# A change to a kernel

A Trainium2 kernel in raw Bass. Each change is traced through the code before it is run; then its result is given, and at the end why.

## The inputs

From the reference program:

~~~python
D_MODEL = 1024
BATCH = 1
SEQ = 256
DEPTH = 1
GRID_W = 64
CTX_LEN = 256
N_HEADS = 16
Q_RANK = 256
KV_RANK = 128
NOPE_DIM = 64
ROPE_DIM = 32
V_DIM = 64
ROPE_THETA = 10000.0
Q_BLOCK = 128
ATTN_SCALE = (NOPE_DIM + ROPE_DIM) ** -0.5
CONV_CH = D_MODEL
CONV_WIDTH = 31
CONV_HALF = CONV_WIDTH // 2
P_HEADS = 8
N_KEYS = 128
N_EXPERTS = N_KEYS * N_KEYS
P_DK = 256
P_TOPK = 16
P_CHUNK = 128
EPS = 1e-6
OFF_Q = 0
OFF_KV = Q_RANK
OFF_CONV = Q_RANK + KV_RANK + ROPE_DIM
OFF_GATE = OFF_CONV + 2 * CONV_CH
N_IN = OFF_GATE + 2 * D_MODEL
CHUNK = 64
QBLOCK = 128
SB_HEADS = 8
SB_HEAD_DIM = 64
SB_WIDTH = SB_HEADS * SB_HEAD_DIM
HG_HEADS = 8
HG_KDIM = 64
HG_VDIM = 64
HG_WIDTH = HG_HEADS * HG_KDIM
HG_VWIDTH = HG_HEADS * HG_VDIM
N_BRANCHES = 2
N_GROUPS = 4
EXPERTS_PER_GROUP = 4
N_EXPERTS_2 = N_GROUPS * EXPERTS_PER_GROUP
TOP_K_INNER = 2
D_EXPERT = 512
IN_COLS = 3 * SB_WIDTH + 2 * HG_WIDTH + 2 * HG_VWIDTH + N_BRANCHES * D_MODEL
_drawn_inputs = setup_inputs
def setup_inputs(seed=0):
    out = dict(first_inputs(seed))
    for name, value in second_inputs(seed + 1).items():
        if name != "x":
            out[name + "_2"] = value
    return out
def setup_inputs(seed=0):
    import zlib
    import numpy as np
    out = dict(_drawn_inputs(seed))
    spreads = {}
    factors = {'q_norm_g': 8.0,
     'kv_norm_g': 3.707,
     'conv_b': 2.738,
     'conv_ln_g': 2.699,
     'conv_ln_b': 5.574,
     'ln1_g_2': 3.234,
     'hg_norm_g_2': 15.208,
     'hg_lb_logits_2': 6.24,
     'b_router_expert_2': 59.312,
     'final_g_2': 7.487,
     'ln2_g_2': 8.0,
     'b_router_group_2': 8.0}
    for name, (base, spread) in spreads.items():
        noise = np.random.default_rng([zlib.crc32(name.encode()), seed]).standard_normal(out[name].shape)
        drawn = base * np.exp(spread * noise) if base else spread * noise
        out[name] = __import__('jax').numpy.asarray(drawn.astype(out[name].dtype))
    for name, factor in factors.items():
        out[name] = (out[name] * factor).astype(out[name].dtype)
    return out
~~~

## The kernel

This version passes the check below. Parts that the changes do not touch are left out, as marked.

~~~python
from contextlib import ExitStack
import numpy as np
# ... lines 3 to 8 stand in the diff
AX = mybir.AxisListType
P = 128
D = 1024
T = 256
TT = T // P
K = D // P
EPS = 1e-6
SLOT = 4096
RING = 3
GRID_W = 64
HEADS, NOPE, ROPE, VD = 16, 64, 32, 64
Q_RANK, KV_RANK = 256, 128
ATTN_SCALE = (NOPE + ROPE) ** -0.5
TAPS = 31
HALF = TAPS // 2
PH, TOPK, NKEYS = 8, 16, 128
SBH, SBD = 8, 64
# ... lines 26 to 31 stand in the diff
_at = 0
for _name, _n in (("b_mod", 48), ("norm1_g", K), ("norm2_g", K), ("q_g", 2), ("kv_g", 1),
                  ("conv_b", K), ("ln_g", K), ("ln_b", K), ("final_g", K), ("ln1_g", K),
                  ("hg_g", 4), ("lb0", 4), ("lb1", 4), ("ln2_g", K), ("final_g2", K)):
    VEC[_name] = (_at, _n)
    _at += _n
NVEC = _at
STREAM, BLOCKS = {}, 0
for _name, _n in (("mod1", 4), ("w_in", 5), ("gate_mod2", 12), ("w_uq", 1), ("w_ukv", 1),
                  ("merge", 4), ("w_out", 2), ("w_pq", 4), ("keys", 1), ("peer", 64),
                  ("w_in2", 11), ("branch2", 2), ("w_out2", 2), ("moe", 48)):
    STREAM[_name] = BLOCKS
# ... lines 44 to 63 left out
def tile_plan():
    readers, first = [], {}
    def add(name, n, reader):
        first[name] = len(readers)
        readers.extend([reader] * n)
# ... lines 69 to 93 left out
    for kind, n in second_order():
        add(f"{kind}{n}", 1, "act" if kind == "p" else "dve")
    add("hglev", 8 * 4 + 2, "dve")
    add("osb", 4, "act")
    add("ohg", 4, "act")
# ... lines 99 to 105 stand in the diff
    order = attention_order()
    with ExitStack() as ctx:
        def sb(name, shape, dt=F32):
            return ctx.enter_context(nc.sbuf_tensor(name, shape, dt))
        def sem(name):
            return ctx.enter_context(nc.semaphore(name))
        ring = [sb(f"ring{i}", [P, SLOT]) for i in range(RING)]
        xT = sb("xT", [P, K, T])
        hT = sb("hT", [P, K, T])
# ... lines 115 to 126 left out
        psD = [ctx.enter_context(nc.psum_tensor(f"psD{i}", [P, 512], F32)) for i in range(4)]
        psY = ctx.enter_context(nc.psum_tensor("psY", [P, 2048], F32))
        ident, ones, iota = cst[:, 0:128], cst[:, 128:256], cst[:, 256:384]
# ... lines 130 to 133 left out
        def ar(at, *shape):
            n = int(np.prod(shape))
            v = arena[:, at:at + n]
            if len(shape) == 2:
                v = v.rearrange("p (a b) -> p a b", a=shape[0])
            if len(shape) == 3:
                v = v.rearrange("p (a b c) -> p a b c", a=shape[0], b=shape[1])
            return v
# ... lines 142 to 180 left out
        tri_lt, tri_gt, blk64 = cst2[:, 0, :], cst2[:, 1, :], cst2[:, 2, :]
        reset = ar(1280, 1024)
        sq2 = ar(2304, K, T)
        qs, ks, vs = ar(4352, 4, T), ar(5376, 4, T), ar(6400, TT, 512)
        qh, fh, kh = ar(7424, 4, T), ar(8448, 4, T), ar(9472, 4, T)
        lf, cum = ar(10496, 4, T), ar(11520, 4, T)
        ih, gh = ar(12544, TT, 512), ar(13568, 4, T)
        gates2 = ar(14592, 16, T)
        ysb, ohg = ar(18688, 4, T), ar(19712, 4, T)
        Xl = ar(20736, 2, 4, T)
        El, Dl = ar(22784, 4, T), ar(23808, 4, T)
        Sc = ar(24832, SBH, 3 * P)
        sbz = ar(20736, 2, 5, 3 * P)
# ... lines 194 to 207 stand in the diff
        w_used = sem("w_used")
        in_c, in_x, in_ctx, in_small = sem("in_c"), sem("in_x"), sem("in_ctx"), sem("in_small")
        in_cst2, in_router = sem("in_cst2"), sem("in_router")
        tile_ready = sem("tile_ready")
        tile_free = {"act": sem("tile_free_act"), "dve": sem("tile_free_dve")}
        stat_ready, stat_used = sem("stat_ready"), sem("stat_used")
        sq_ready, inv_ready, rstd_ready = sem("sq_ready"), sem("inv_ready"), sem("rstd_ready")
        dve_step, act_step, pool_step = sem("dve_step"), sem("act_step"), sem("pool_step")
# ... lines 216 to 219 left out
        h_ready = sem("h_ready")
# ... lines 221 to 231 left out
        x_ready = sem("x_ready")
# ... lines 233 to 236 left out
        y_zero = sem("y_zero")
        u_done, gelu_done, wgt_done, v_done = sem("u_done"), sem("gelu_done"), sem("wgt_done"), sem("v_done")
        blk2 = {n: sem("r2_" + n) for n in ("qks", "vs", "qh", "sig", "ih", "gh", "gates")}
        f_ready, lf_ready, hgsum_ready = sem("f_ready"), sem("lf_ready"), sem("hgsum_ready")
        lb_exp, lb_ready = sem("lb_exp"), sem("lb_ready")
        dl_ready, el_ready, xl_ready = sem("dl_ready"), sem("el_ready"), sem("xl_ready")
# ... lines 243 to 251 stand in the diff
        PEER0, MOE0 = STREAM["peer"], STREAM["moe"]
        @block.sync
        def _(sp):
            def load(idx, src, n=SLOT):
                if idx >= RING:
                    sp.wait_ge(w_used, idx - RING + 1)
                sp.dma_start(ring[idx % RING][:, 0:n], src).then_inc(w_loaded[idx % RING], 16)
            for i in range(4):
                load(STREAM["mod1"] + i, w["w_mod"][i])
            for i in range(5):
                load(STREAM["w_in"] + i, w["w_in"][i])
# ... lines 263 to 275 left out
            with sp.Fori(0, 21) as it:
                for j in range(RING):
                    sp.wait_ge(w_used, it * RING + (PEER0 + j - RING + 1))
                    slot = (PEER0 + j) % RING
                    sp.dma_start(ring[slot][:], w["tables"][bass.ds(it * RING + j, 1)]
                                 .rearrange("a p n -> (a p) n")).then_inc(w_loaded[slot], 16)
            load(PEER0 + 63, w["tables"][63])
            for i in range(11):
                load(STREAM["w_in2"] + i, w["w_in2"][i])
            load(STREAM["branch2"], w["w_bsb"])
# ... lines 286 to 297 stand in the diff
        @block.tensor
        def _(pe):
            def use(idx):
                pe.wait_ge(w_loaded[idx % RING], 16 * (idx // RING + 1))
                return ring[idx % RING]
            def tile(n):
                if n >= 4:
                    who = readers[n - 4]
                    pe.wait_ge(tile_free[who], readers[:n - 3].count(who))
                return psD[n % 4]
            def group(dst, pairs, frees=0):
                for i, (a, b) in enumerate(pairs):
                    last = nc.tensor.matmul(dst, a, b, start=(i == 0), stop=(i == len(pairs) - 1))
                    if i == 0 and frees:
                        last.then_inc(w_used, frees)
                return last
            def stat(name, lhs, parts, n=T, frees=0):
                i = STATS.index(name)
                if i >= 2:
                    pe.wait_ge(stat_used, i - 1)
                group(aux(i % 2)[:, 0:n], [(lhs, x) for x in parts], frees).then_inc(stat_ready, 1)
            def chunks(a):
                return [a[:, k, :] for k in range(a.shape[1])]
# ... lines 321 to 325 left out
            def modulation(b, idx, frees):
# ... lines 327 to 330 left out
                for k in range(K):
# ... lines 332 to 334 left out
                    if k == 0 and frees:
                        last.then_inc(w_used, frees)
                last.then_inc(mparts_ready, 1)
            def modulation_sums(n, b):
# ... lines 339 to 344 left out
                last.then_inc(tile_ready, 1)
            def proj(wt, f, src, cols=512, parts=K, at=0):
                return [(wt[:, k * cols + at + f * P:k * cols + at + (f + 1) * P], src[:, k, :]) for k in range(parts)]
            def pair(n, wt, f, src, frees=0):
                ps = tile(n)
                group(ps[:, 0:T], proj(wt, f, src), frees)
                group(ps[:, T:2 * T], proj(wt, f + 1, src)).then_inc(tile_ready, 1)
# ... lines 352 to 360 left out
            pe.wait_ge(h_ready, 1)
# ... lines 362 to 385 left out
            for m in range(8):
                ps = tile(TILE["q"] + m)
                group(ps[:, 0:T], proj(wt, 2 * m, cqn, 2048, 2), 1 if m == 0 else 0)
                group(ps[:, T:2 * T], proj(wt, 2 * m + 1, cqn, 2048, 2)).then_inc(tile_ready, 1)
            wt = use(STREAM["w_ukv"])
            pe.wait_ge(qkv_norm_ready, 3)
            for h in range(HEADS):
                ps = tile(TILE["k"] + h)
                group(ps[0:NOPE, :], [(wt[:, h * NOPE:(h + 1) * NOPE], ckvn)]).then_inc(tile_ready, 1)
            for n in range(8):
                ps = tile(TILE["v"] + n)
                group(ps[:, :], [(ckvn[:, (n // 2) * P:(n // 2 + 1) * P],
                                  wt[:, D + (n % 2) * 512:D + (n % 2 + 1) * 512])]).then_inc(tile_ready, 1)
# ... lines 399 to 406 left out
            for kind, n in order:
# ... lines 408 to 419 left out
                else:
                    ps = tile(ATT[kind, n])
                    pe.wait_ge(pt_copied, 2 * n + 2)
                    lo = VD * (n % 2)
# ... lines 424 to 503 left out
            pe.wait_ge(h_ready, 3)
# ... lines 505 to 507 left out
            def by_token(n, wt, t, frees):
                ps = tile(n)
                group(ps[:, :], [(hT[:, k, t * P:(t + 1) * P], wt[:, k * 512:(k + 1) * 512]) for k in range(K)],
                      frees).then_inc(tile_ready, 1)
# ... lines 512 to 516 left out
            for kind, n in second_order():
# ... lines 518 to 524 left out
                elif kind == "z":
                    lo, hp = SBD * (n % 2), n // 2
                    ps = tile(i)
                    group(ps[:, 0:T], [(ks[lo:lo + SBD, hp, 0:P], qs[lo:lo + SBD, hp, :])])
                    group(ps[:, T:3 * P], [(ks[lo:lo + SBD, hp, P:T], qs[lo:lo + SBD, hp, P:T])]).then_inc(tile_ready, 1)
                else:
# ... lines 531 to 535 left out
                    nc.tensor.matmul(ps[:, T:3 * P], tri_gt, nk[:, T:3 * P], start=True,
                                     stop=True).then_inc(tile_ready, 1)
            at = TILE["hglev"]
            for level in range(8):
# ... lines 540 to 544 left out
                for i in range(4):
                    ps = tile(at)
                    at += 1
                    for j in range(4):
                        lo, hp, st = 64 * (i % 2), 2 * (i // 2) + j // 2, j % 2
# ... lines 550 to 553 left out
                    last.then_inc(tile_ready, 1)
            pe.wait_ge(xl_ready, 8)
            for half in range(2):
                ps = tile(at)
                at += 1
                for j in range(4):
                    hp, lo = j, 64 * half
                    last = nc.tensor.matmul(ps[:, j * P:(j + 1) * P], Xl[lo:lo + 64, 0, hp, 0:P],
                                            Xl[lo:lo + 64, 0, hp, P:T], start=True, stop=True)
                last.then_inc(tile_ready, 1)
            def values(n, v, s, hp):
                ps = tile(n)
                for j in range(2):
                    h, lo = 2 * hp + j, 64 * j
# ... lines 568 to 571 left out
                last.then_inc(tile_ready, 1)
# ... lines 573 to 576 left out
            pe.wait_ge(tile_free["dve"], readers[:TILE["hglev"] + 34].count("dve"))
# ... lines 578 to 580 left out
            for i in range(2):
                stat(f"hg{i}", blk64, [sq2[:, 2 * i:2 * i + 2, :].rearrange("p a t -> p (a t)")], 2 * T)
            pe.wait_ge(osb_ready, 4)
            pe.wait_ge(ohg_ready, 1)
            wa, wc = use(STREAM["branch2"]), use(STREAM["branch2"] + 1)
            for m in range(8):
                ps = tile(TILE["merge2"] + m)
                group(ps[:, 0:T], proj(wa, m, ysb, D, 4), 1 if m == 0 else 0)
                group(ps[:, T:2 * T], proj(wc, m, ohg, D, 4)).then_inc(tile_ready, 1)
            pe.wait_ge(merged_ready, 16)
            for m in range(4):
                wt = use(STREAM["w_out2"] + m // 2)
                pair(TILE["out2"] + m, wt, 2 * (m % 2), merged2, {0: 2, 2: 1}.get(m, 0))
            pe.wait_ge(sq_ready, 10)
            stat("x3", ones, chunks(sq2))
            pe.wait_ge(h_ready, 4)
            pe.wait_ge(in_router, 32)
            ps = tile(TILE["router"])
            for t in range(TT):
# ... lines 600 to 636 stand in the diff
        def _(act):
            step = [0]
            def seq(ins):
                step[0] += 1
                ins.then_inc(act_step, 1)
                act.wait_ge(act_step, step[0])
            def fn(dst, src, f, **kw):
                return nc.scalar.activation(dst, src, f, **kw)
            def flat(a):
                return a.rearrange("p a t -> p (a t)")
            def take(n):
                act.wait_ge(tile_ready, n + 1)
                return psD[n % 4]
            act.dma_start(cT[:].rearrange("p a b -> p (a b)"), w["cT"]).then_inc(in_c, 16)
            act.dma_start(xT[:].rearrange("p a b -> p (a b)"), w["xT"]).then_inc(in_x, 16)
            act.dma_start(flat(ctxT), w["ctxT"]).then_inc(in_ctx, 16)
# ... lines 653 to 656 left out
            fn(cS[:], cT[:], ACT.Silu).then_inc(c_silu, 1)
            def square(dst, src):
                return fn(dst, src, ACT.Square).then_inc(sq_ready, 1)
# ... lines 660 to 670 left out
            def modulation_parts(b):
                act.wait_ge(mparts_ready, b + 1)
                fn(mparts[:, b % 2, :], aux(2 + b % 2), ACT.Copy).then_inc(mparts_copied, 1)
            def modulation_out(n, b):
                ps = take(n)
                fn(flat(mod[:, 4 * b:4 * b + 8, :]), ps[:, 0:16], ACT.Copy).then_inc(tile_free["act"], 1)
# ... lines 677 to 681 left out
            fn(flat(cq), ps[:, :], ACT.Copy).then_inc(tile_free["act"], 1)
            for i in range(2):
# ... lines 684 to 686 left out
                fn(krope[64:hi, i * T:(i + 1) * T], ps[64:hi, T:2 * T], ACT.Copy).then_inc(tile_free["act"], 1)
# ... lines 688 to 699 left out
            for i in range(4):
                for m, n in ((2 * i, f"gate{i}"), (2 * i + 1, f"gate{i}b")):
                    ps = take(TILE[n])
                    fn(flat(gates[:, 2 * m:2 * m + 2, :]), ps[:, :], ACT.Sigmoid).then_inc(tile_free["act"], 1)
# ... lines 704 to 708 left out
            for h in range(HEADS):
                ps = take(TILE["k"] + h)
                fn(kT[0:NOPE, h, :], ps[0:NOPE, :], ACT.Copy).then_inc(tile_free["act"], 1)
            act.wait_ge(tile_free["act"], readers[:TILE["k"] + HEADS].count("act"))
            act.sem_inc(k_ready, HEADS)
            for n in range(8):
                ps = take(TILE["v"] + n)
                fn(V[:, n // 2, (n % 2) * 512:(n % 2 + 1) * 512], ps[:, :], ACT.Copy).then_inc(tile_free["act"], 1)
            act.wait_ge(tile_free["act"], readers[:TILE["v"] + 8].count("act"))
            act.sem_inc(v_ready, 8)
# ... lines 719 to 726 left out
            def turned(n):
                act.wait_ge(pt_ready, n + 1)
                h, t = divmod(n, TT)
                if h >= 2:
                    act.wait_ge(tile_ready, ATT["O", h - 2] + 1)
                fn(PT[:, h % 2, :, t * P:(t + 1) * P], aux(2 + n % 2).rearrange("p (j q) -> p j q", j=4),
                   ACT.Copy).then_inc(pt_copied, 1)
# ... lines 734 to 749 left out
            for m in range(8):
                ps = take(TILE["pq"] + m)
                fn(flat(qpT[:, 2 * m:2 * m + 2, :]), ps[:, :], ACT.Copy).then_inc(tile_free["act"], 1)
            act.wait_ge(tile_free["act"], readers[:TILE["pq"] + 8].count("act"))
            act.sem_inc(qp_ready, 8)
            for n in range(8):
                t, g = divmod(n, 4)
                ps = take(TILE["scores"] + n)
                fn(sc[:, t, 4 * g:4 * g + 4, :].rearrange("p a b -> p (a b)"), ps[:, :],
                   ACT.Copy).then_inc(tile_free["act"], 1)
            act.wait_ge(tile_free["act"], readers[:TILE["scores"] + 8].count("act"))
            act.sem_inc(sc_ready, 1)
# ... lines 762 to 767 left out
            act.sem_inc(gate_copied, 2)
            with act.Fori(0, T // 8) as it:
                for j in range(2):
                    act.wait_ge(gb_done, it * 2 + (j + 3))
                    fn(by_tok[:, bass.ds(it * 8 + 4 * j, 4), :], psD[2 + j].rearrange("p (t e) -> p t e", t=4),
                       ACT.Copy).then_inc(gate_copied, 1)
            act.wait_ge(gate_copied, T // 4 + 2)
            act.sem_inc(gelu_done, 2)
            with act.Fori(0, NKEYS // 2) as it:
                for j in range(2):
                    act.wait_ge(u_done, it * 2 + (j + 1))
                    act.wait_ge(wgt_done, it * 2 + (j + 1))
                    fn(gel[:, j, :], psD[j][:, 0:T], ACT.Gelu).then_inc(gelu_done, 1)
            act.wait_ge(x_ready, 16)
# ... lines 782 to 788 left out
            act.wait_ge(x_ready, 17)
# ... lines 790 to 792 left out
            for m in range(4):
                ps = take(TILE["qks"] + m)
                dst = (qs if m < 2 else ks)[:, 2 * (m % 2):2 * (m % 2) + 2, :]
                fn(flat(dst), ps[:, :], ACT.Copy, scale=SBD ** -0.5 if m < 2 else 1.0).then_inc(tile_free["act"], 1)
            act.wait_ge(tile_free["act"], readers[:TILE["qks"] + 4].count("act"))
            act.sem_inc(blk2["qks"], 4)
            for t in range(TT):
                ps = take(TILE["vs"] + t)
                fn(vs[:, t, :], ps[:, :], ACT.Copy).then_inc(tile_free["act"], 1)
            places = [(d, i) for d in (qh, fh, ih, gh) for i in range(2)]
            for kind, n in second_order():
                i = TILE[f"{kind}{n}"]
                if kind == "p":
                    ps = take(i)
                    if n >= 8:
                        dst = flat(gates2[:, 2 * (n - 8):2 * (n - 8) + 2, :])
                    elif n // 2 == 2:
                        dst = ih[:, n % 2, :]
                    else:
                        d, j = places[n]
                        dst = flat(d[:, 2 * j:2 * j + 2, :])
                    fn(dst, ps[:, :], ACT.Copy).then_inc(tile_free["act"], 1)
# ... lines 815 to 825 left out
            act.wait_ge(tile_free["act"], readers[:TILE["hglev"]].count("act"))
            fn(flat(fh), flat(fh), ACT.Sigmoid).then_inc(blk2["sig"], 1)
            fn(flat(gates2), flat(gates2), ACT.Sigmoid).then_inc(blk2["gates"], 1)
            fn(flat(qh), flat(qh), ACT.Silu).then_inc(blk2["qh"], 1)
            fn(flat(gh), flat(gh), ACT.Silu).then_inc(blk2["gh"], 1)
            act.sem_inc(blk2["ih"], 2)
            act.wait_ge(f_ready, 1)
            fn(flat(lf), flat(fh), ACT.Ln).then_inc(lf_ready, 1)
            for level in range(1, 9):
                act.wait_ge(dl_ready, level)
                fn(flat(El), flat(Dl), ACT.Exp).then_inc(el_ready, 1)
            for hp in range(4):
                ps = take(TILE["osb"] + hp)
                fn(ysb[:, hp, :], ps[:, 0:T], ACT.Copy).then_inc(tile_free["act"], 1)
            for hp in range(4):
                ps = take(TILE["ohg"] + hp)
                fn(ohg[:, hp, :], ps[:, 0:T], ACT.Copy).then_inc(tile_free["act"], 1)
            act.wait_ge(tile_free["act"], readers[:TILE["ohg"] + 4].count("act"))
            act.sem_inc(osb_ready, 4)
            square(flat(sq2[:, 0:4, :]), flat(ohg))
            root(2 * T)
            root(2 * T)
            act.wait_ge(x_ready, 25)
            act.dma_start(w_router.rearrange("p a b -> p (a b)"), w["w_router"]).then_inc(in_router, 16)
# ... lines 850 to 869 stand in the diff
        @block.gpsimd
        def _(pool):
            pool.wait_ge(rstd_ready, 2)
            r = wk(512, T).rearrange("p (a t) -> p a t", a=1).broadcast_to([P, K, T])
# ... lines 874 to 881 left out
            for j in range(2):
                src = krope[64:96, j * T:(j + 1) * T].rearrange("p (a t) -> p a t", a=1).broadcast_to([32, HEADS, T])
                nc.gpsimd.tensor_copy(kT[64:96, :, j * T:(j + 1) * T], src).then_inc(kr_spread, 1)
        @block.vector
        def _(dve):
            step = [0]
            def seq(ins):
                step[0] += 1
                ins.then_inc(dve_step, 1)
                dve.wait_ge(dve_step, step[0])
            def mark(ins):
                step[0] += 1
                ins.then_inc(dve_step, 1)
                return step[0]
            def take(n):
                dve.wait_ge(tile_ready, n + 1)
                return psD[n % 4]
            tt, ts, stt = nc.vector.tensor_tensor, nc.vector.tensor_scalar, nc.vector.scalar_tensor_tensor
            def flat(a):
                return a.rearrange("p a t -> p (a t)")
# ... lines 902 to 904 left out
            def inverse(name, dim, n=T):
# ... lines 906 to 909 left out
                ts(wk(0, n), aux(i % 2)[:, 0:n], 1.0 / dim, EPS, ALU.mult, ALU.add).then_inc(stat_used, 1)
# ... lines 911 to 916 left out
            nc.vector.memset(psY[:, 1024:2048], 0.0).then_inc(mparts_zero, 1)
# ... lines 918 to 924 left out
            for j in range(2):
                stt(gx[:, j, :], mod[:, SC1, j], 1.0, vcol("norm1_g", 0, K), ALU.add, ALU.mult).then_inc(gain_ready, 1)
# ... lines 927 to 929 left out
            last.then_inc(h_ready, 1)
# ... lines 931 to 936 left out
            for m in range(K):
# ... lines 938 to 942 left out
                dve.sem_inc(glu_used, 1)
# ... lines 944 to 947 left out
                for j in range(2, TAPS):
                    dve.wait_ge(dve_step, s[j % 2])
# ... lines 950 to 952 left out
                dve.wait_ge(dve_step, max(s))
# ... lines 954 to 959 left out
            for i in range(2):
                stt(cqn[:, i, :], cq[:, i, :], vcol("q_g", i), r, ALU.mult, ALU.mult).then_inc(qkv_norm_ready, 1)
            r = rstd(4, 2 * T)
            stt(ckvn, ckv, vcol("kv_g"), r, ALU.mult, ALU.mult).then_inc(qkv_norm_ready, 1)
            dve.wait_ge(tile_free["act"], readers[:TILE["mod2_3"] + 1].count("act"))
# ... lines 965 to 983 left out
            def head_out(h):
                ps = take(ATT["O", h])
                lo = VD * (h % 2)
# ... lines 987 to 1132 left out
            for kind, n in second_order():
                i = TILE.get(f"{kind}{n}")
                z = sbz[:, n % 2]
                if kind == "z":
# ... lines 1137 to 1139 left out
                    stt(z[:, 3, :], ps[:, 0:3 * P], 0.0, z[:, 1, :], ALU.max, ALU.add).then_inc(tile_free["dve"], 1)
                    dve.wait_ge(tile_free["dve"], readers[:i + 1].count("dve"))
                    tt(diagonal(z[:, 3, :]), diagonal(z[:, 3, :]), tri2, ALU.mult).then_inc(nk_ready, 1)
                elif kind == "l":
                    ps = take(i)
                    dve.wait_ge(dve_step, step[0])
                    tt(z[:, 4, :], z[:, 2, :], ps[:, 0:3 * P], ALU.subtract).then_inc(arg_ready, 1)
                    dve.wait_ge(arg_ready, n + 1)
                    dve.sem_inc(tile_free["dve"], 1)
# ... lines 1149 to 1156 left out
            dve.wait_ge(dve_step, last)
            ts(flat(kh), flat(fh), -1.0, 1.0, ALU.mult, ALU.add).then_inc(f_ready, 1)
# ... lines 1159 to 1199 left out
            for level in range(8):
# ... lines 1201 to 1203 left out
                for i in range(4):
                    ps = take(at).rearrange("p (h c q) -> p h c q", h=2, c=2)
                    h0 = 4 * (i // 2) + i % 2
                    dst = Sc[:, h0:h0 + 3:2, :].rearrange("p h (c q) -> p h c q", c=3)[:, :, 0:3:2, :]
# ... lines 1208 to 1216 left out
            for half in range(2):
                ps = take(at).rearrange("p (h q) -> p h q", h=4)
                nc.vector.tensor_copy(Sc[:, half:half + 7:2, P:T], ps).then_inc(tile_free["dve"], 1)
# ... lines 1220 to 1225 left out
            dve.wait_ge(dve_step, last)
            dve.wait_ge(blk2["gh"], 1)
            tt(flat(ohg), flat(ohg), flat(gh), ALU.mult).then_inc(ohg_ready, 1)
            dve.wait_ge(blk2["gates"], 1)
            merge(TILE["merge2"], gates2.rearrange("p (b m) t -> p m b t", b=2), mpair2, merged2)
            for m in range(4):
                ps = take(TILE["out2"] + m)
                for j in range(2):
                    k = 2 * m + j
                    tt(xT[:, k, :], ps[:, j * T:(j + 1) * T], xT[:, k, :], ALU.add).then_inc(x_ready, 1)
                dve.wait_ge(x_ready, 17 + 2 * m + 2)
                dve.sem_inc(tile_free["dve"], 1)
            inverse("x3", D)
            normed(11, hT, lambda k: vcol("ln2_g", k)).then_inc(h_ready, 1)
            dve.wait_ge(in_router, 32)
            ps = take(TILE["router"])
# ... lines 1242 to 1248 stand in the diff
                seq(nc.vector.tensor_reduce(top, src, AX.X, ALU.max))
                seq(tt(hot, src, top.rearrange("p (t a) -> p t a", a=1).broadcast_to([P, TT, 4]), ALU.is_equal))
                seq(ts(hot, hot, -BIG, BIG, ALU.mult, ALU.add))
                seq(tt(hot, hot, iota4, ALU.add))
                seq(nc.vector.tensor_reduce(tmp, hot, AX.X, ALU.min))
                seq(tt(hot, iota4, tmp.rearrange("p (t a) -> p t a", a=1).broadcast_to([P, TT, 4]), ALU.is_equal))
            def r2(at, n=TT):
                return rt[:, at:at + n]
            def r24(at):
                return rt[:, at:at + 8].rearrange("p (t n) -> p t n", t=TT)
# ... lines 1259 to 1261 left out
            gtop, ghot, tmp1 = r2(60), r24(64), r2(72)
            first_best(gl, gtop, ghot, tmp1)
            tt(r24(0), gl, spread(gtop), ALU.subtract).then_inc(rmax, 1)
            dve.wait_ge(rexp, 1)
            seq(nc.vector.tensor_reduce(r2(74), r24(0), AX.X, ALU.add))
            seq(nc.vector.reciprocal(r2(74), r2(74)))
            ing, pr = r24(80), rt[:, 96:112].rearrange("p (g n) -> p g n", g=4)
            for t in range(TT):
                seq(tt(pr, lg[:, t, 4:20].rearrange("p (g n) -> p g n", g=4),
                       ghot[:, t, :].rearrange("p (g a) -> p g a", a=1).broadcast_to([P, 4, 4]), ALU.mult))
                seq(nc.vector.tensor_reduce(ing[:, t, :], pr.rearrange("p g n -> p n g"), AX.X, ALU.add))
            t1, hot1, t2, hot2 = r2(112), r24(116), r2(124), r24(128)
            first_best(ing, t1, hot1, tmp1)
            rest = r24(136)
# ... lines 1276 to 1281 stand in the diff
            seq(nc.vector.reciprocal(r2(144), r2(144)))
            seq(tt(r2(144), r2(144), r2(74), ALU.mult))
            seq(tt(r2(146), r2(144), r2(8), ALU.mult))
# ... lines 1285 to 1310 stand in the diff
            inverse("x4", D)
            r = rstd(12)
            for k in range(K):
                stt(hT[:, k, :], xT[:, k, :], vcol("final_g2", k), r, ALU.mult, ALU.mult).then_inc(out_ready, 1)
def cols(a, block=512):
    k, n = a.shape[0] // P, a.shape[1] // block
    return a.reshape(k, P, n, block).transpose(2, 1, 0, 3).reshape(n, P, k * block)
def feat(a):
    return a.reshape(-1, P).T
def constants():
# ... lines 1321 to 1324 left out
    axis, half, f = d // 16, d // 8 % 2, d % 8
# ... lines 1326 to 1341 left out
def pack(i):
    def a(name):
        return np.asarray(i[name], np.float32)
# ... lines 1345 to 1352 left out
    for m in range(K):
        order += list(range(c0 + m * P, c0 + (m + 1) * P)) + list(range(c0 + D + m * P, c0 + D + (m + 1) * P))
    order += list(range(g0, g0 + 2 * D))
# ... lines 1356 to 1358 left out
        uq += list(range(b, b + NOPE + ROPE)) + list(b + NOPE + swap)
    ukv = a("w_ukv")[0].reshape(P, HEADS, 2, 64).transpose(0, 2, 1, 3).reshape(P, 2 * D)
    u = a("u_experts")[0].reshape(P, NKEYS, K, P).transpose(1, 3, 2, 0).reshape(NKEYS // 2, 2, P, D)
    v = a("v_experts")[0].reshape(P, NKEYS, D).transpose(1, 0, 2).reshape(NKEYS // 2, 2, P, D)
# ... lines 1363 to 1373 stand in the diff
        a("conv_ln_g")[0], a("conv_ln_b")[0], a("final_g"), a("ln1_g_2")[0], a("hg_norm_g_2")[0], lb[0], lb[1],
        a("ln2_g_2")[0], a("final_g_2"))], 1)
    cst, cst2, lmask, reset = constants()
    router = np.concatenate([a("w_router_group_2")[0], a("w_router_expert_2")[0]], 1)
    return {
        "w_mod": cols(a("w_mod")[0]),
        "w_in": cols(w_in[:, order]),
        "w_uq": cols(a("w_uq")[0][:, uq], 2048)[0],
        "w_ukv": ukv,
        "w_o": cols(a("w_o_mla")[0]),
# ... lines 1384 to 1414 left out
~~~

## The check

Each version is built for the chip and then run in the instruction-level simulator with its race detector on. The run must end, and the outputs must be finite and agree with the reference within bounds. A version can fail by a data race, a semaphore race, a deadlock, NaN or inf, wrong values, a read of memory that it has not written, or a refusal by the build. The simulator fills memory that was never written with NaN and refuses most reads of bytes that still belong to an earlier tile.

## Change 1, to the kernel above

~~~diff
--- before.py
+++ after.py
@@ -3,6 +3,7 @@
 import concourse.bass as bass
 from concourse import mybir
 F32 = mybir.dt.float32
+I32 = mybir.dt.int32
 U32 = mybir.dt.uint32
 ALU = mybir.AluOpType
 ACT = mybir.ActivationFunctionType
@@ -26,6 +27,9 @@
 CHUNK = 64
 GROUPS, PER_GROUP = 4, 4
 NEXP = GROUPS * PER_GROUP
+PAIRS = NEXP // 2
+SEAT = 64
+ROUNDS = T // SEAT
 LEVELS = 7
 NEG = -3.0e38
 VEC = {}
@@ -99,7 +103,8 @@
     add("merge2", 8, "dve")
     add("out2", 4, "dve")
     add("router", 1, "dve")
-    add("comb", 8, "act")
+    add("hrow", 4, "act")
+    add("place", 1, "dve")
     return readers, first, at
 def build(nc, w, out):
     readers, TILE, ATT = tile_plan()
@@ -194,14 +199,21 @@
         sba = ar(27904, SBH, 3 * P)
         merged2 = ar(20736, K, T)
         mpair2 = ar(22784, 2, 2, T)
-        combT = ar(0, NEXP, T)
         rt = ar(4096, 512)
-        comb = ar(4608, TT, NEXP)
-        sgl = ar(4864, 2, T)
-        tmpa = ar(5376, 2, T)
-        hid = ar(5888, 4, T)
+        comb, mask = ar(4608, TT, NEXP), ar(4640, TT, NEXP)
+        seat = ar(4672, TT, NEXP * ROUNDS + 2)
+        seat_w = ar(4820, TT, NEXP * ROUNDS + 2)
+        rounds = ar(4960, 2).bitcast(I32)
         w_router = ar(6912, K, 20)
         b_router = ar(7072, 20)
+        hrow = ar(8192, TT, D)
+        seated = ar(10240, K, P)
+        hot, hotw = ar(11264, TT, P), ar(11520, TT, P)
+        sgl = ar(11776, 2, 512)
+        hid, hidT = ar(12800, 512), ar(13312, 4, P)
+        yrow = ar(13824, D)
+        hotT = ar(14848, T)
+        mslot = [ring[(STREAM["moe"] + i) % RING] for i in range(3)] + [ar(20480 + SLOT * i, SLOT) for i in range(3)]
         def aux(i):
             return psY[:, 512 * i:512 * (i + 1)]
         w_loaded = [sem(f"w_loaded{i}") for i in range(RING)]
@@ -243,9 +255,14 @@
         zabs, sp_ready, nk_ready, arg_ready, a_exp, a_masked = (
             sem("zabs"), sem("sp_ready"), sem("nk_ready"), sem("arg_ready"), sem("a_exp"), sem("a_masked"))
         osb_ready, ohg_raw, ohg_ready = sem("osb_ready"), sem("ohg_raw"), sem("ohg_ready")
-        rmax, rexp, comb_ready, combT_ready = sem("rmax"), sem("rexp"), sem("comb_ready"), sem("combT_ready")
+        rmax, rexp, mask_ready, rounds_ready = sem("rmax"), sem("rexp"), sem("mask_ready"), sem("rounds_ready")
+        m_loaded, m_used = [sem(f"m_loaded{i}") for i in range(6)], sem("m_used")
+        hot_ready, hotw_ready, seated_done, seated_ready = (
+            sem("hot_ready"), sem("hotw_ready"), sem("seated_done"), sem("seated_ready"))
         gu_done, silu_done, hid_done, down_done = sem("gu_done"), sem("silu_done"), sem("hid_done"), sem("down_done")
-        up_done = sem("up_done")
+        hidT_done, hidT_ready, hotT_done, hotT_ready = (
+            sem("hidT_done"), sem("hidT_ready"), sem("hotT_done"), sem("hotT_ready"))
+        yrow_act, yrow_dve, scattered = sem("yrow_act"), sem("yrow_dve"), sem("scattered")
         out_ready, stored = sem("out_ready"), sem("stored")
         block = ctx.enter_context(nc.Block())
         SH1, SC1, G1, SH2, SC2, G2 = (slice(K * i, K * (i + 1)) for i in range(6))
@@ -286,12 +303,26 @@
             load(STREAM["branch2"] + 1, w["w_bhg"])
             for i in range(2):
                 load(STREAM["w_out2"] + i, w["w_out2"][i])
-            with sp.Fori(0, NEXP) as e:
-                for j in range(RING):
-                    sp.wait_ge(w_used, e * RING + (MOE0 + j - RING + 1))
-                    slot = (MOE0 + j) % RING
-                    sp.dma_start(ring[slot][:], w["experts"][bass.ds(e * RING + j, 1)]
-                                 .rearrange("a p n -> (a p) n")).then_inc(w_loaded[slot], 16)
+            used = (2, 2, 4, 4, 5, 6)
+            def expert_load(j, src):
+                sp.dma_start(mslot[j][:, 0:SLOT], src).then_inc(m_loaded[j], 16)
+            for j in range(3):
+                sp.wait_ge(w_used, MOE0 + j - RING + 1)
+                expert_load(j, w["experts"][j])
+            sp.wait_ge(x_ready, 25)
+            for j in range(3, 6):
+                expert_load(j, w["experts"][j])
+            def pair_load(turn, p):
+                for j in range(6):
+                    sp.wait_ge(m_used, turn * 6 + (used[j] - 6))
+                    expert_load(j, w["experts"][bass.ds(p * 6 + j, 1)].rearrange("a p n -> (a p) n"))
+            with sp.Fori(1, PAIRS) as p:
+                pair_load(p, p)
+            sp.wait_ge(rounds_ready, 1)
+            n_rounds = sp.value_load(rounds[0:1, 0:1], min_val=1, max_val=ROUNDS)
+            with sp.Fori(1, n_rounds) as r:
+                with sp.Fori(0, PAIRS) as p:
+                    pair_load(r * PAIRS + p, p)
             sp.wait_ge(out_ready, K)
             sp.dma_start(out, hT[:].rearrange("p k t -> p (k t)")).then_inc(stored, 16)
             sp.wait_ge(stored, 16)
@@ -600,37 +631,85 @@
                 last = group(ps[:, 20 * t:20 * (t + 1)], [(hT[:, k, t * P:(t + 1) * P], w_router[:, k, :])
                                                           for k in range(K)])
             last.then_inc(tile_ready, 1)
-            pe.wait_ge(comb_ready, 1)
-            for n in range(8):
-                ps = tile(TILE["comb"] + n)
+            for n in range(4):
+                t, ps = n // 2, tile(TILE["hrow"] + n)
                 for j in range(4):
-                    e, t = 2 * n + j // 2, j % 2
-                    last = nc.tensor.matmul(ps[:, j * P:(j + 1) * P], comb[:, t, e:e + 1].broadcast_to([P, P]),
-                                            ident, start=True, stop=True)
+                    last = nc.tensor.transpose(ps[:, j * P:(j + 1) * P], hT[:, 4 * (n % 2) + j, t * P:(t + 1) * P],
+                                               ident)
                 last.then_inc(tile_ready, 1)
+            pe.wait_ge(mask_ready, 1)
+            ps = tile(TILE["place"])
+            group(ps[:, 0:NEXP], [(tri_lt, mask[:, 0, :])])
+            group(ps[:, NEXP:2 * NEXP], [(ones, mask[:, 0, :]), (tri_lt, mask[:, 1, :])])
+            group(ps[:, 2 * NEXP:3 * NEXP], [(ones, mask[:, 0, :]), (ones, mask[:, 1, :])]).then_inc(tile_ready, 1)
+            def seat_tokens(half):
+                for j in range(4):
+                    k = 4 * half + j
+                    last = group(psD[0][:, j * P:(j + 1) * P],
+                                 [(hrow[:, t, k * P:(k + 1) * P], hot[:, t, :]) for t in range(TT)])
+                last.then_inc(seated_done, 1)
+            def gate_up(bank, side, wg, wu, frees):
+                for k in range(K):
+                    lhs = seated[:, k, 64 * side:64 * (side + 1)]
+                    for lo, wt in ((0, wg), (64, wu)):
+                        last = nc.tensor.matmul(psD[bank][lo:lo + 64, :], lhs, wt[:, k * 512:(k + 1) * 512],
+                                                start=(k == 0), stop=(k == K - 1))
+                        if k + lo == 0 and frees:
+                            last.then_inc(m_used, frees)
+                last.then_inc(gu_done, 1)
+            def down(bank, side, wd, frees):
+                for f in range(4):
+                    for lo in (0, 64):
+                        last = nc.tensor.matmul(psD[bank][lo:lo + 64, :], hidT[:, f, 64 * side:64 * (side + 1)],
+                                                wd[:, f * D + 8 * lo:f * D + 8 * lo + 512],
+                                                start=(f == 0), stop=(f == 3))
+                        if f + lo == 0:
+                            last.then_inc(m_used, frees)
+                last.then_inc(down_done, 1)
+            pe.wait_ge(rounds_ready, 1)
+            turns = pe.value_load(rounds[0:1, 1:2], min_val=PAIRS, max_val=PAIRS * ROUNDS)
             pe.wait_ge(tile_free["act"], readers.count("act"))
-            pe.wait_ge(combT_ready, 8)
+            pe.wait_ge(tile_free["dve"], readers.count("dve"))
             pe.wait_ge(y_zero, 2)
-            with pe.Fori(0, NEXP) as e:
-                for j in range(2):
-                    slot = (MOE0 + j) % RING
-                    pe.wait_ge(w_loaded[slot], e * 16 + 16 * ((MOE0 + j) // RING + 1))
-                wg, wu = ring[MOE0 % RING], ring[(MOE0 + 1) % RING]
+            pe.wait_ge(hot_ready, 1)
+            seat_tokens(0)
+            pe.wait_ge(seated_ready, 1)
+            seat_tokens(1)
+            with pe.Fori(0, turns) as n:
+                pe.wait_ge(seated_ready, n * 2 + 2)
+                for j in (0, 1):
+                    pe.wait_ge(m_loaded[j], n * 16 + 16)
+                gate_up(1, 0, mslot[0], mslot[1], 0)
+                for j in (2, 3):
+                    pe.wait_ge(m_loaded[j], n * 16 + 16)
+                gate_up(3, 1, mslot[2], mslot[3], 2)
+                pe.wait_ge(hot_ready, n + 2)
+                seat_tokens(0)
+                pe.wait_ge(hid_done, n * 2 + 2)
                 for f in range(4):
-                    pe.wait_ge(hid_done, e * 4 + (f + 1))
-                    group(psD[f][:, 0:T], proj(wg, f, hT), 1 if f == 0 else 0)
-                    group(psD[f][:, T:2 * T], proj(wu, f, hT)).then_inc(gu_done, 1)
-                slot = (MOE0 + 2) % RING
-                pe.wait_ge(w_loaded[slot], e * 16 + 16 * ((MOE0 + 2) // RING + 1))
-                wd = ring[slot]
-                for f in range(4):
-                    pe.wait_ge(hid_done, e * 4 + (f + 5))
-                    for m in range(K):
-                        last = nc.tensor.matmul(psY[:, m * T:(m + 1) * T], wd[:, f * D + m * P:f * D + (m + 1) * P],
-                                                hid[:, f, :], start=False, stop=False, skip_group_check=True)
-                        if f + m == 0:
-                            last.then_inc(w_used, 2)
-                last.then_inc(down_done, 1)
+                    last = nc.tensor.transpose(psD[2][:, f * P:(f + 1) * P], hid[:, f * P:(f + 1) * P], ident)
+                last.then_inc(hidT_done, 1)
+                pe.wait_ge(seated_ready, n * 2 + 3)
+                seat_tokens(1)
+                pe.wait_ge(hidT_ready, n + 1)
+                pe.wait_ge(m_loaded[4], n * 16 + 16)
+                down(1, 0, mslot[4], 2)
+                pe.wait_ge(hotw_ready, n + 1)
+                pe.wait_ge(seated_ready, n * 2 + 4)
+                for t in range(TT):
+                    last = nc.tensor.transpose(psD[0][:, t * P:(t + 1) * P], hotw[:, t, :], ident)
+                last.then_inc(hotT_done, 1)
+                pe.wait_ge(m_loaded[5], n * 16 + 16)
+                down(3, 1, mslot[5], 1)
+                pe.wait_ge(hotT_ready, n + 1)
+                pe.wait_ge(yrow_act, n * 2 + 2)
+                pe.wait_ge(yrow_dve, n * 2 + 2)
+                for m in range(K):
+                    last = nc.tensor.matmul(psY[:, m * T:(m + 1) * T], yrow[:, m * P:(m + 1) * P], hotT,
+                                            start=False, stop=False, skip_group_check=True)
+                    if m == 0:
+                        last.then_inc(m_used, 1)
+                last.then_inc(scattered, 1)
             pe.wait_ge(sq_ready, 11)
             stat("x4", ones, chunks(sq2))
         @block.scalar
@@ -850,20 +929,32 @@
             act.dma_start(b_router, w["b_router"].broadcast_to([P, 20])).then_inc(in_router, 16)
             square(flat(sq2), xT[:].rearrange("p a b -> p (a b)"))
             root()
+            act.wait_ge(h_ready, 4)
+            for n in range(4):
+                ps = take(TILE["hrow"] + n)
+                fn(hrow[:, n // 2, (n % 2) * 512:(n % 2 + 1) * 512], ps[:, :], ACT.Copy).then_inc(tile_free["act"], 1)
             act.wait_ge(rmax, 1)
             fn(rt[:, 0:8], rt[:, 0:8], ACT.Exp).then_inc(rexp, 1)
             act.wait_ge(rmax, 2)
             fn(rt[:, 8:10], rt[:, 8:10], ACT.Exp).then_inc(rexp, 1)
-            for n in range(8):
-                ps = take(TILE["comb"] + n)
-                fn(flat(combT[:, 2 * n:2 * n + 2, :]), ps[:, :], ACT.Copy).then_inc(tile_free["act"], 1)
-            act.wait_ge(tile_free["act"], readers.count("act"))
-            act.sem_inc(combT_ready, 8)
-            with act.Fori(0, NEXP) as e:
-                for f in range(4):
-                    act.wait_ge(gu_done, e * 4 + (f + 1))
-                    act.wait_ge(hid_done, e * 4 + (f + 3))
-                    fn(sgl[:, f % 2, :], psD[f][:, 0:T], ACT.Silu).then_inc(silu_done, 1)
+            act.wait_ge(rounds_ready, 1)
+            turns = act.value_load(rounds[0:1, 1:2], min_val=PAIRS, max_val=PAIRS * ROUNDS)
+            def seated_out(half, count):
+                act.wait_ge(seated_done, count)
+                fn(flat(seated[:, 4 * half:4 * half + 4, :]), psD[0][:, :], ACT.Copy).then_inc(seated_ready, 1)
+            seated_out(0, 1)
+            seated_out(1, 2)
+            with act.Fori(0, turns) as n:
+                for side, bank in ((0, 1), (1, 3)):
+                    act.wait_ge(gu_done, n * 2 + (side + 1))
+                    fn(sgl[64:128, side, :], psD[bank][0:64, :], ACT.Silu).then_inc(silu_done, 1)
+                seated_out(0, n * 2 + 3)
+                act.wait_ge(hidT_done, n + 1)
+                fn(flat(hidT), psD[2][:, :], ACT.Copy).then_inc(hidT_ready, 1)
+                seated_out(1, n * 2 + 4)
+                for side, bank in ((0, 1), (1, 3)):
+                    act.wait_ge(down_done, n * 2 + (side + 1))
+                    fn(yrow[64 * side:64 * (side + 1), 0:512], psD[bank][0:64, :], ACT.Copy).then_inc(yrow_act, 1)
             act.wait_ge(x_ready, 33)
             square(flat(sq2), xT[:].rearrange("p a b -> p (a b)"))
             root()
@@ -1242,7 +1333,7 @@
             lg = rt[:, 16:56].rearrange("p (t n) -> p t n", t=TT)
             tt(lg, ps[:, 0:40].rearrange("p (t n) -> p t n", t=TT),
                b_router.rearrange("p (a n) -> p a n", a=1).broadcast_to([P, TT, 20]), ALU.add).then_inc(tile_free["dve"], 1)
-            dve.wait_ge(tile_free["dve"], readers.count("dve"))
+            dve.wait_ge(tile_free["dve"], readers[:TILE["router"] + 1].count("dve"))
             iota4 = iota[:, 0:4].rearrange("p (a n) -> p a n", a=1).broadcast_to([P, TT, 4])
             BIG = 64.0
             def first_best(src, top, hot, tmp):
@@ -1276,6 +1367,17 @@
             seq(ts(rest, hot1, NEG, None, ALU.mult))
             seq(tt(rest, rest, ing, ALU.add))
             first_best(rest, t2, hot2, tmp1)
+            def by_expert(dst, inner):
+                for t in range(TT):
+                    last = mark(tt(dst[:, t, :].rearrange("p (g n) -> p g n", g=4),
+                                   ghot[:, t, :].rearrange("p (g a) -> p g a", a=1).broadcast_to([P, 4, 4]),
+                                   inner[:, t, :].rearrange("p (a n) -> p a n", a=1).broadcast_to([P, 4, 4]),
+                                   ALU.mult))
+                return last
+            both = r24(164)
+            seq(tt(both, hot1, hot2, ALU.add))
+            dve.wait_ge(dve_step, by_expert(mask, both))
+            dve.sem_inc(mask_ready, 1)
             tt(r2(8), t2, t1, ALU.subtract).then_inc(rmax, 1)
             dve.wait_ge(rexp, 2)
             seq(ts(r2(144), r2(8), 1.0, None, ALU.add))
@@ -1285,26 +1387,49 @@
             seq(tt(hot1, hot1, spread(r2(144)), ALU.mult))
             seq(tt(hot2, hot2, spread(r2(146)), ALU.mult))
             seq(tt(hot1, hot1, hot2, ALU.add))
-            for t in range(TT):
-                last = mark(tt(comb[:, t, :].rearrange("p (g n) -> p g n", g=4),
-                               ghot[:, t, :].rearrange("p (g a) -> p g a", a=1).broadcast_to([P, 4, 4]),
-                               hot1[:, t, :].rearrange("p (a n) -> p a n", a=1).broadcast_to([P, 4, 4]), ALU.mult))
-            dve.wait_ge(dve_step, last)
-            dve.sem_inc(comb_ready, 1)
+            dve.wait_ge(dve_step, by_expert(comb, hot1))
+            FAR = 4096.0
+            ps = take(TILE["place"])
+            mark(nc.vector.tensor_reduce(r2(150, 1), ps[:, 2 * NEXP:3 * NEXP], AX.X, ALU.max))
+            stt(mask, mask, -FAR, ps[:, 0:2 * NEXP].rearrange("p (t e) -> p t e", t=TT),
+                ALU.mult, ALU.add).then_inc(tile_free["dve"], 1)
+            dve.wait_ge(tile_free["dve"], readers.count("dve"))
+            seq(ts(rt[:, 152:152 + ROUNDS], iota[:, 0:ROUNDS], float(SEAT), None, ALU.mult))
+            seq(ts(rt[:, 152:152 + ROUNDS], rt[:, 152:152 + ROUNDS], r2(150, 1), None, ALU.is_lt))
+            seq(nc.vector.tensor_reduce(r2(160, 1), rt[:, 152:152 + ROUNDS], AX.X, ALU.add))
+            seq(ts(r2(161, 1), r2(160, 1), float(PAIRS), None, ALU.mult))
+            nc.vector.tensor_copy(rounds, r2(160, 2)).then_inc(rounds_ready, 1)
+            mark(nc.vector.memset(seat[:, :, NEXP * ROUNDS:], -1.0))
+            mark(nc.vector.memset(seat_w[:, :, NEXP * ROUNDS:], 0.0))
+            for r in range(ROUNDS):
+                mark(ts(seat[:, :, r * NEXP:(r + 1) * NEXP], mask, FAR - SEAT * r, None, ALU.add))
+                seq(nc.vector.tensor_copy(seat_w[:, :, r * NEXP:(r + 1) * NEXP], comb))
+            iota64 = iota[:, 0:SEAT].rearrange("p (a b s) -> p a b s", a=1, b=1).broadcast_to([P, TT, 2, SEAT])
+            def by_seat(a, n):
+                return a[:, :, bass.ds(n * 2, 2)].rearrange("p t (e a) -> p t e a", a=1).broadcast_to([P, TT, 2, SEAT])
+            hots, hotws = (x.rearrange("p t (e s) -> p t e s", e=2) for x in (hot, hotw))
+            seat0 = seat[:, :, 0:2].rearrange("p t (e a) -> p t e a", a=1).broadcast_to([P, TT, 2, SEAT])
+            tt(hots, iota64, seat0, ALU.is_equal).then_inc(hot_ready, 1)
             nc.vector.memset(psY[:, :], 0.0).then_inc(y_zero, 1)
-            dve.wait_ge(y_zero, 2)
-            dve.wait_ge(combT_ready, 8)
-            dve.sem_inc(hid_done, 4)
-            with dve.Fori(0, NEXP) as e:
-                for f in range(4):
-                    dve.wait_ge(silu_done, e * 4 + (f + 1))
-                    if f % 2 == 0:
-                        dve.wait_ge(hid_done, e * 4 + (f + 4))
-                    tt(tmpa[:, f % 2, :], sgl[:, f % 2, :], psD[f][:, T:2 * T], ALU.mult).then_inc(up_done, 1)
-                    dve.wait_ge(up_done, e * 4 + (f + 1))
-                    tt(hid[:, f, :], tmpa[:, f % 2, :], combT[:, bass.ds(e, 1), :].rearrange("p a t -> p (a t)"),
+            dve.wait_ge(rounds_ready, 1)
+            turns = dve.value_load(rounds[0:1, 1:2], min_val=PAIRS, max_val=PAIRS * ROUNDS)
+            with dve.Fori(0, turns) as n:
+                dve.wait_ge(hot_ready, n + 1)
+                tt(hotws, hots, by_seat(seat_w, n), ALU.mult).then_inc(hotw_ready, 1)
+                dve.wait_ge(seated_done, n * 2 + 2)
+                dve.wait_ge(hotw_ready, n + 1)
+                tt(hots, iota64, by_seat(seat, n + 1), ALU.is_equal).then_inc(hot_ready, 1)
+                for side, bank in ((0, 1), (1, 3)):
+                    dve.wait_ge(silu_done, n * 2 + (side + 1))
+                    tt(hid[64 * side:64 * (side + 1), :], sgl[64:128, side, :], psD[bank][64:128, :],
                        ALU.mult).then_inc(hid_done, 1)
-            dve.wait_ge(down_done, NEXP)
+                dve.wait_ge(down_done, n * 2 + 1)
+                nc.vector.tensor_copy(yrow[0:64, 512:D], psD[1][64:128, :]).then_inc(yrow_dve, 1)
+                dve.wait_ge(hotT_done, n + 1)
+                nc.vector.tensor_copy(hotT, psD[0][:, 0:T]).then_inc(hotT_ready, 1)
+                dve.wait_ge(down_done, n * 2 + 2)
+                nc.vector.tensor_copy(yrow[64:128, 512:D], psD[3][64:128, :]).then_inc(yrow_dve, 1)
+            dve.wait_ge(scattered, turns)
             for k in range(K):
                 tt(xT[:, k, :], psY[:, k * T:(k + 1) * T], xT[:, k, :], ALU.add).then_inc(x_ready, 1)
             dve.wait_ge(x_ready, 33)
@@ -1363,11 +1488,12 @@
     tables = np.empty((NKEYS // 2, P, 4, D), np.float32)
     tables[:, :, 0:2] = u.transpose(0, 2, 1, 3)
     tables[:, :, 2:4] = v.transpose(0, 2, 1, 3)
-    experts = np.empty((NEXP, 3, P, SLOT), np.float32)
+    experts = np.empty((PAIRS, 6, P, SLOT), np.float32)
     for e in range(NEXP):
-        experts[e, 0] = cols(a("w_exp_gate_2")[0, e])[0]
-        experts[e, 1] = cols(a("w_exp_up_2")[0, e])[0]
-        experts[e, 2] = cols(a("w_exp_down_2")[0, e], D)[0]
+        p, side = divmod(e, 2)
+        experts[p, 2 * side] = cols(a("w_exp_gate_2")[0, e])[0]
+        experts[p, 2 * side + 1] = cols(a("w_exp_up_2")[0, e])[0]
+        experts[p, 4 + side] = cols(a("w_exp_down_2")[0, e], D)[0]
     lb = a("hg_lb_logits_2")
     vec = np.concatenate([feat(v) for v in (
         a("b_mod")[0], a("norm1_g")[0], a("norm2_g")[0], a("q_norm_g")[0], a("kv_norm_g")[0], a("conv_b")[0],
~~~

### Trace

1. The diff, in its order.
- Constants: adds `I32`, `PAIRS` = 8, `SEAT` = 64, `ROUNDS` = 4.
- Tile plan: `comb` (8 act tiles) is replaced by `hrow` (4, act) and `place` (1, dve).
- Arena: new views from 4608 to 15104; `mslot[0..2]` are ring slots, `mslot[3..5]` lie at 20480 to 32768.
- Semaphores: adds `m_loaded[6]`, `m_used`, and the hot, seated, hidT, hotT and yrow counters.
- SP: the three-slot expert loop is replaced by six first loads, a fixed loop over pairs 1 to 7, and a loop whose count is a register.
- PE: adds transposes of `hT`, the placement sums, and a loop over `turns` with seating, gate/up, down and scatter on psD[0..3] and psY.
- ACT and DVE: the matching seat, silu, copy and one-hot work; `rounds` is read back with `value_load`.
- pack: `experts` becomes (8, 6, P, 4096), again 48 blocks.

2. Arena overlap. `comb` 4608–4640, `mask` 4640–4672, `seat` 4672 + 2*66 = 4804, `seat_w` 4820–4952, `rounds` 4960–4962: disjoint, and below `w_router` at 6912. Next come `hrow` 8192–10240, `seated` to 11264, `hot` to 11520, `hotw` to 11776, `sgl` to 12800, `hid` to 13312, `hidT` to 13824, `yrow` to 14848, `hotT` to 15104: also disjoint.
`mslot[3]` starts at 20480, inside the end of `ohg` (19712–20736) and over `merged2`. Could PE still be reading them? `sp.wait_ge(x_ready, 25)` needs all eight `out2` adds, each made after the matmuls that read `merged2`, and these follow the merge2 matmuls that read `ohg`. That closes it. The arena's declared size is left out, so its upper end cannot be checked.

3. The new tiles. ACT takes the four `hrow` tiles in order and DVE takes `place`. The `place` tile reuses the bank of `hrow` 0, and `tile(n)` waits on the act count for it. Its three groups run one after another in one bank. By the Trainium skill's PSUM page a first matmul clears written bits over the bank, not data, so each finished group keeps its sums. DVE reads it with the reduce and then the `stt`; PE touches psD again only after `rounds_ready`, which follows both through `seq`. This closes.

4. Seat values. For a chosen token, `mask * -4096 + place`, then `+ 4096 - 64*r`, gives `place - 64*r`; an unchosen one stays at 3904 or above and matches no entry of `iota64`. With a maximum load of 70, the comparison of 0, 64, 128, 192 counts two rounds and `turns` = 16. Turn n reads columns 2n and 2n+1; the last turn prefetches n+1, at most columns 64 and 65, which the memsets fill. The definition of `tri_lt` is left out; any strict triangle gives distinct seats.

5. The new `m_used` count. Per turn: `gate_up(3, ...)` adds 2 at its first matmul, `down(1, ...)` adds 2, `down(3, ...)` adds 1, the scatter adds 1, giving 6. The thresholds `used = (2, 2, 4, 4, 5, 6)` match: slots 0 and 1 are done when side 1's gate starts, 2 and 3 when the first down starts, 4 when the second starts, 5 when the scatter starts. The Trainium skill's TensorE page has matmuls completing in program order, so a later matmul's increment covers earlier ones. For turn 1, slot 0 waits for 2, and for turn 7, slot 5 waits for 42: both reachable if PE advances.

6. The hand-over from `w_used`. The first three loads still use the old counter:
`sp.wait_ge(w_used, MOE0 + j - RING + 1)`.
Summing the stream: 4+5+12+1+1+4+2+4+1+64+11+2+2 = 113, so `MOE0` = 113. The waits are 111 for j = 0, 112 for j = 1, 113 for j = 2. Load j = 2 goes into the slot of block 112, which is `w_out2[1]`. Who reports block 112 as used?
- merge2 gives `1 if m == 0 else 0`: that covers the last `w_in2` block.
- out2 gives `{0: 2, 2: 1}.get(m, 0)`: 2 at m = 0 for the two `branch2` blocks, 1 at m = 2 for `w_out2[0]`.
- At m = 3 nothing is added, so `w_out2[1]` is not yet reported when out2 ends.
In the old kernel the report came from the removed expert loop: `group(psD[f][:, 0:T], proj(wg, f, hT), 1 if f == 0 else 0)`. At e = 0 its first matmul freed the block before the gate weights, namely 112.

7. Is the base really 112 at that point, although many earlier increments are left out? The old loop fixes it. It added 1 at gate and 2 at down, and SP waited for `e * RING + (MOE0 + j - RING + 1)`. At e = 0, j = 2 that is 113, and at e = 1, j = 0 (wait 114) and j = 1 (wait 115) it needed the down's +2. With a base of 112 the gate makes 113 and the down 115, freeing gate and up exactly. With a base of 113 the gate's first matmul would make 114 and free the gate slot while it was still being read. The passing version therefore ends out2 at 112.

8. Does any new line make up the missing one? In the added code PE increments only `m_used`, never `w_used`: `gate_up` and `down` use `last.then_inc(m_used, frees)`, and so does the scatter. `stat("x3", ones, chunks(sq2))` and the router group pass no frees, the transposes have none, and `place` and `seat_tokens` call `group` without frees. `stat("x4", ...)` comes after the loop and also passes none. So `w_used` stops at 112.

9. Running the start by hand. SP passes 111 and 112, issues j = 0 and j = 1, then stands at `w_used >= 113`. Loads j = 2 to 5 stand behind that wait in SP's stream and are not issued. PE seats the tokens, passes `m_loaded[0]` and `m_loaded[1]` at 16, runs `gate_up(1, 0, ...)`, and then waits on `m_loaded[2] >= 16`. PE's next release would be on `m_used`, which SP is not yet waiting for. ACT does side 0's silu and stops at `gu_done >= 2`; DVE forms side 0's `hid` and stops at `silu_done >= 2`. No engine can move.

10. Places met before this. On the first trip ACT reads partitions 0–63 of psD[1] and DVE reads 64–127 of it, after `silu_done`: ordered. DVE's `tt(hid[64 * side:...], sgl[64:128, ...], psD[bank][64:128, :])` has one PSUM input, which is legal. psD[0] is refilled only after `seated_ready`. `y_zero` reaches 2 before PE's loop. `value_load` on SP, PE, ACT and DVE follows `rounds_ready`, though its builder rules are not shown. No earlier failure is visible.

11. Weighing. The one certain fault is the lost `w_used` increment for the last `w_out2` block: it depends on no schedule or data, and no earlier race or refusal appears. The forecast is a hang, with SP at `w_used >= 113` and PE at `m_loaded[2] >= 16`.

Verdict before the run: it deadlocks (chance of passing: 4 in 100).

### Result

The version deadlocked.

~~~text
DeadlockException: Deadlock detected!
simulate(): machine quiescent with 10 timeline(s) still parked — deadlock:
  The program has branches, so an instruction said to be still to come may never run.
  Core 0: SP is stuck at I-191 (DMACopy, kernel.py:308): w_used (Sem103) is 112 and must be >= 113. Everything found on this core that adds to it has run; PE I-2792 (Matmult, kernel.py:341) is the last in program order.
  Core 0: PL is stuck at I-6206 (EventSemaphore, just after kernel.py:975): barrier_Pool_Activation_PE_DVE_SP_gather (Sem96) is 0 and must be >= 4. SP I-6203 (Drain, just after kernel.py:327) would add 1, but comes 52 instructions after I-191, where SP is stuck; 3 more instructions would add to it.
  Core 0: PE is stuck at I-2946 (EventSemaphore, just before kernel.py:655): m_loaded2 (Sem196) is 0 and must be >= 16. SP I-191 (DMACopy, kernel.py:308) would add 16, but SP is stuck at it; 2 more instructions would add to it.
  Core 0: ACT is stuck at I-3815 (Activation, kernel.py:723): gu_done (Sem205) is 1 and must be >= 2. PE I-2944 (Matmult, kernel.py:655) adds 1 on each pass of its loop, and PE is stuc
~~~

## Trying a fix

Steps 6 to 9 found it: SP waits at kernel.py:308 for `w_used` 113 against 112, holding PE at `m_loaded2`, 0 of 16, and ACT at `gu_done`, 1 of 2. One increment after the last read of `w_out2[1]` is due; the x3 statistic's first matmul can carry it. The message is cut.

~~~diff
--- before.py
+++ after.py
@@ -624,5 +624,5 @@
                 pair(TILE["out2"] + m, wt, 2 * (m % 2), merged2, {0: 2, 2: 1}.get(m, 0))
             pe.wait_ge(sq_ready, 10)
-            stat("x3", ones, chunks(sq2))
+            stat("x3", ones, chunks(sq2), frees=1)
             pe.wait_ge(h_ready, 4)
             pe.wait_ge(in_router, 32)
~~~

The x3 statistic follows all of out2 on PE, so its first matmul completes after the last read of block 112 and raises `w_used` to exactly 113. It waits on no expert load, so no new cycle arises. What remains is what the hang hid: the interleaved groups of side 1 and of `down` in one bank at partitions 0 and 64, and the register-counted loops. The `m_used` arithmetic and buffer hand-overs hold when recounted, so a pass is more likely than not. Chance of passing: 80 in 100.

The patched version deadlocked.

~~~text
DeadlockException: Deadlock detected!
simulate(): machine quiescent with 5 timeline(s) still parked — deadlock:
  The program has branches, so an instruction said to be still to come may never run.
  Core 0: SP is stuck at I-6221 (FusedRegOps, just before kernel.py:308): m_used (Sem200) is 48 and must be >= 50. Everything found on this core that adds to it has run; PE I-3020 (Matmult, kernel.py:708) is the last in program order.
  Core 0: PL is stuck at I-6206 (EventSemaphore, just after kernel.py:975): barrier_Pool_Activation_PE_DVE_SP_gather (Sem96) is 3 and must be >= 4. SP I-6203 (Drain, just after kernel.py:327) would add 1, but comes 20 instructions after I-6221, where SP is stuck.
[cut]
~~~

### A second try, on top of the first

The first fault is gone; another that it hid now shows. SP waits for `m_used` 50 against 48; the message is cut. PE counts 6 a turn, so 48 means eight turns: `turns` is 8 and `n_rounds` 1. SP's threshold 50 is turn 9, slot 0: 54 + 2 - 6; turn 8 asked 48 at most. Hence the added `with sp.Fori(1, n_rounds) as r:`, empty in intent, ran its body for r = 1: likely the loop tests its bound after the body. Its p = 1 load waits for a turn that PE never takes. A loop that always has a pass would repair it. From 0, each round can load pairs 1 to 7, then pair 0 ahead; the last spare load needs only 48. No other printed loop can be empty.

~~~diff
--- before.py
+++ after.py
@@ -317,11 +317,14 @@
                     sp.wait_ge(m_used, turn * 6 + (used[j] - 6))
                     expert_load(j, w["experts"][bass.ds(p * 6 + j, 1)].rearrange("a p n -> (a p) n"))
-            with sp.Fori(1, PAIRS) as p:
-                pair_load(p, p)
             sp.wait_ge(rounds_ready, 1)
             n_rounds = sp.value_load(rounds[0:1, 0:1], min_val=1, max_val=ROUNDS)
-            with sp.Fori(1, n_rounds) as r:
-                with sp.Fori(0, PAIRS) as p:
+            with sp.Fori(0, n_rounds) as r:
+                with sp.Fori(1, PAIRS) as p:
                     pair_load(r * PAIRS + p, p)
+                for j in range(6):
+                    sp.wait_ge(m_used, r * (6 * PAIRS) + (6 * PAIRS - 6 + used[j]))
+                    expert_load(j, w["experts"][j])
+                for j in range(6):
+                    sp.wait_ge(m_loaded[j], r * (16 * PAIRS) + (16 * PAIRS + 16))
             sp.wait_ge(out_ready, K)
             sp.dma_start(out, hT[:].rearrange("p k t -> p (k t)")).then_inc(stored, 16)
~~~

With one round SP loads turns 1 to 7, then pair 0 at thresholds 44 to 48, all reached, and waits for each slot at 144, nine loads of 16. Moving the `rounds_ready` wait ahead closes no cycle, since PE raises `m_used` only after passing it. PE, ACT and DVE seem to have reached the closing barrier already, so little control flow remains untried. The main remaining risk is wrong output values, which the hang left uncompared. Chance of passing: 84 in 100.

The patched version passed the check.

The pass shows the release and the reworked SP loop suffice together; the patched version was not run on a chip. That the loop tests its bound after its body stays a guess about builder code, which the run fits. The patch cures both faults. The first try's recount of `m_used` held for the turns that PE takes, not for the extra pass of SP's loop. A loop that always has a pass is one repair; skipping the loop when `n_rounds` is 1 would be another. The message puts `n_rounds` at 1 for these inputs, so the run does not try later rounds. By count they agree: for r = 1 the spare loads wait for `m_used` 92 to 96, which sixteen turns reach, and `m_loaded` for 272, seventeen loads of 16. Each round's six last loads must land before SP goes on. After the last round, pair 0 is loaded without a reader.

## Why change 1 failed

A wait ends only when the increments made to its semaphore reach its threshold; that rule is read from the code. Before the change, the first expert gate matmul supplied the release through `1 if f == 0 else 0`. The second fault follows the same rule: no load may wait for a turn that PE never takes, so a loop that runs its body even when its bounds are equal, as this one seems to, must be skipped in that case, have bounds that always allow a pass, or wait in the extra pass only for counts that PE reaches. The old `sp.Fori(0, NEXP)` always had passes. A chip would hang too: the Trainium skill's page on debugging hangs lists unsatisfiable semaphore waits as a cause.

The trace in hindsight. Steps 6 to 8 decided the first fault: the block sum, the missing release at m = 3 and the search of the new PE code for a replacement all hold. Step 7 inferred the base of 112 from the old loop, because earlier `w_used` increments are left out; the first message confirms it. Step 9's stopping points for SP, PE and ACT also match. DVE's stop is not in the printed part.

The trace named no second fault. Step 4 worked through a load of 70, which makes two rounds, and step 5 checked thresholds only for turns 1 and 7. Neither tried a single round, where `sp.Fori(1, n_rounds)` has equal bounds. Working `n_rounds` = 1 through SP's loop would have raised the question that the second run answered.

Step 2 left the arena's size open and step 4 left `tri_lt` open. The patched version keeps those lines, so neither fails the check.

To carry over. When a change removes instructions that also increment a semaphore, total the increments that remain before each wait still made on it, and find which remaining instruction makes up for the removed ones. Then try each new register-counted loop at its smallest count, and ask whether it may safely have no pass.
